# A change to a kernel

A Trainium2 kernel in raw Bass. Each change is traced through the code before it is run; then its result is given, and at the end why.

## The inputs

From the reference program:

~~~python
D_MODEL = 1024
BATCH = 1
SEQ = 512
DEPTH = 1
HEAD_DIM = 64
NSA_HEADS = 8
NSA_KV_GROUPS = 2
NSA_GROUP_SIZE = NSA_HEADS // NSA_KV_GROUPS
CMP_BLOCK = 32
CMP_STRIDE = 16
CMP_HIDDEN = 128
SEL_BLOCK = 64
SEL_TOP_N = 16
WINDOW = 512
Q_BLOCK = 128
FORCE_BONUS = 1.0e4
ROPE_THETA = 500000.0
ROPE_DIM = HEAD_DIM // 4
SGU_GROUPS = 4
SGU_CHUNK = 128
SGU_WIDTH = 512
SGU_GROUP_DIM = SGU_WIDTH // SGU_GROUPS
FFN_HIDDEN = -(-(8 * D_MODEL) // (3 * 256)) * 256
Q_WIDTH = NSA_HEADS * HEAD_DIM
KV_WIDTH = NSA_KV_GROUPS * HEAD_DIM
NSA_GATE_WIDTH = 3 * NSA_HEADS
MERGE_GATE_WIDTH = 2 * D_MODEL
IN_PROJ_WIDTH = Q_WIDTH + 6 * KV_WIDTH + NSA_GATE_WIDTH + 2 * SGU_WIDTH + MERGE_GATE_WIDTH
DEEPNORM_ALPHA = (2.0 * DEPTH) ** 0.25
DEEPNORM_BETA = (8.0 * DEPTH) ** -0.25
LN_EPS = 1e-5
NEG_INF = -1e30
kernel_name = "nsa_gmlp_hybrid_deepnorm"
~~~

The reference program's inputs, by name, type and shape:

~~~text
x: float32 [1, 512, 1024]
positions: int32 [1, 512]
w_in: float32 [1, 1024, 4376]
pe_ck: float32 [1, 32, 64]
w_ck1: float32 [1, 2048, 128]
w_ck2: float32 [1, 128, 64]
pe_cv: float32 [1, 32, 64]
w_cv1: float32 [1, 2048, 128]
w_cv2: float32 [1, 128, 64]
ln_sgu_g: float32 [1, 512]
ln_sgu_b: float32 [1, 512]
w_spatial: float32 [1, 4, 128, 128]
b_spatial: float32 [1, 4, 128]
w_branch_nsa: float32 [1, 512, 1024]
w_branch_sgu: float32 [1, 512, 1024]
w_out: float32 [1, 1024, 1024]
ln1_g: float32 [1, 1024]
ln1_b: float32 [1, 1024]
w_ffn_gate: float32 [1, 1024, 2816]
w_ffn_up: float32 [1, 1024, 2816]
w_ffn_down: float32 [1, 2816, 1024]
ln2_g: float32 [1, 1024]
ln2_b: float32 [1, 1024]
~~~

## The kernel

This version passes the check below. Parts that the changes do not touch are left out, as marked.

~~~python
def build_layer(nc, T):
    import math
    from contextlib import ExitStack
    import numpy as np
    import concourse.bass as bass
    from concourse import mybir
    fp32 = mybir.dt.float32
    f32r = mybir.dt.float32r
    i32 = mybir.dt.int32
    ALU = mybir.AluOpType
    ACT = mybir.ActivationFunctionType
    AX = mybir.AxisListType
    ds = bass.ds
    P = 128
    SEQ, D = T["x"].shape[1:]
    MT = SEQ // P
    KD = D // P
    DH = 64
    G, R = 2, 4
    PAIRS = R
    NCB = 31
    NB = 32
    STRIDE, BLOCK = 16, 32
    SG = 512
    F = T["w_ffn_gate"].shape[2]
    FT = F // P
    HALF = 8
    SCALE = DH ** -0.5
    NEG = -1e30
    ALPHA = 2.0 ** 0.25
    EPS = 1e-5
    GATE_W = 3 * G * R
    C_Q, C_KVA, C_KVB = 0, 512, 1024
    N_KVB = 2 * P + GATE_W
    C_U = C_KVB + N_KVB
    C_V = C_U + SG
    C_MERGE = C_V + SG
    U_Q, U_KVA, U_KVB, U_V, U_U = 0, 2, 4, 6, 8
    U_CK, U_MERGE0, U_CV, U_MERGE1 = 10, 11, 12, 13
    U_FILL0 = 14
    N_MERGE = 2 * D // 256
    U_BRANCH = U_FILL0 + N_MERGE - 2
    U_OUT = U_BRANCH + 4
    U_FFN = U_OUT + 4
    U_DOWN = U_FFN + FT
    N_DOWN = FT // 2
    TILE_ORDER = (0, 1, 3, 2)
    FILL_SHARE = {0: 1.0, 1: 1.1, 2: 1.0, 3: 1.1, -1: 0.95}
    FILL_BRANCH = (2.75, 1.75, 2.2)
    FILL_FIRST = 3
    BIAS_COLS = 704
    x_d = T["x"][0].rearrange("(m p) c -> p m c", p=P)
    out_d = T["out"][0].rearrange("(m p) c -> p m c", p=P)
    w_in_d = T["w_in"][0].rearrange("(k p) n -> p k n", p=P)
    ck1_d = T["w_ck1"][0].rearrange("(j p) h -> p j h", p=P)
    cv1_d = T["w_cv1"][0].rearrange("(j p) h -> p j h", p=P)
    nsa_d = T["w_branch_nsa"][0].rearrange("(g k d) n -> g d k n", g=G, k=PAIRS)
# ... lines 58 to 62 left out
    def as_rows(v):
        return v.rearrange("n -> () n").broadcast_to([P, v.shape[0]])
    FREQ = [float(np.float32(500000.0 ** (-j / HALF))) for j in range(HALF)]
    MAGIC = 1.5 * 2.0 ** 23
# ... lines 67 to 69 left out
    PI_IN = 3.1415925
    with ExitStack() as ctx:
        def sb(name, shape, dt, scope=ctx):
            return scope.enter_context(nc.sbuf_tensor(name, shape, dt))
        def sem(name):
            return ctx.enter_context(nc.semaphore(name))
# ... lines 76 to 137 left out
        second = ExitStack()
        hid_sg = sb("hid_sg", [P, 2, SEQ], fp32, second)
        y = sb("y", [P, MT, D], fp32, second)
        lng = sb("lng", [P, 2, D], fp32, second)
        lnb = sb("lnb", [P, 2, D], fp32, second)
        stat = sb("stat", [P, MT, 2, 6], fp32, second)
        mv = sb("mv", [P, MT, 2], fp32, second)
        nrm = sb("nrm", [P, MT, 5], fp32, second)
        early = ExitStack()
        sb("fact_before", [P, FT - 8, SEQ], fp32, early)
        first_h = sb("first_h", [P, 2048], f32r, early)
        first_l = sb("first_l", [P, 2048], f32r, early)
        early.close()
# ... lines 151 to 176 left out
        def att(t, off, n):
            return t[:, off:off + n]
        def q_t(g):
            return att((ath, atl)[g], 0, 2048).rearrange("p (k s) -> p k s", k=PAIRS)
        def each_head(src):
            return src.rearrange("p (g k n) -> p g k n", g=G, k=1).broadcast_to([P, G, PAIRS, NB])
        def rows_of(g):
            return slice(DH * g, DH * g + DH)
        def k_t(t, br, g):
            return att(t, 2048 + 512 * (G * br + g), 512)
# ... lines 187 to 192 left out
        ah = xh[:, :, :].rearrange("p (r f) s -> p r f s", f=2)
        al = xl[:, :, :].rearrange("p (r f) s -> p r f s", f=2)
        ps = ctx.enter_context(nc.psum_tensor("ps", [P, 8, 512], fp32))
        PT0, O0, M0 = 2, 4, 6
        def ring(t, slot):
            return t[slot][:, :] if t is stage else t[:, slot, :]
        def w4(t, slot, n=512):
            return ring(t, slot)[:, 0:4 * n].rearrange("p (k n) -> p k n", k=4)
        def w8(t, slot):
            return ring(t, slot).rearrange("p (k n) -> p k n", k=8)
        def w2d(t, slot):
            return ring(t, slot).rearrange("p (f n) -> p f n", f=2)
        def w16(t, slot):
            return ring(t, slot).rearrange("p (j h) -> p j h", j=16)
        LATE = (96, -96)
        def arrived(u):
            if u < U_FILL0:
                return u % 2, 32 * (u // 2)
            if u <= U_BRANCH:
                return 0, 32 * (U_FILL0 // 2 - 1) + 32 * (u - U_FILL0 + 1)
            return u % 2, 32 * (u // 2) + LATE[u % 2]
# ... lines 214 to 223 left out
        pool_step, dve_step = sem("pool_step"), sem("dve_step")
# ... lines 225 to 248 left out
        o_top, o_end, vz_zero, vs_ok = sem("o_top"), sem("o_end"), sem("vz_zero"), sem("vs_ok")
        st_done, st_hi, st_lo = sem("st_done"), sem("st_hi"), sem("st_lo")
        sig_ok = sem("sig_ok")
        br_done, br_prod = sem("br_done"), sem("br_prod")
        mg_ok, mg_hi, mg_lo = sem("mg_ok"), sem("mg_hi"), sem("mg_lo")
        x2_arrived, ln_arrived = sem("x2_arrived"), sem("ln_arrived")
        var_ok, sq_ok, centred, scaled = sem("var_ok"), sem("sq_ok"), sem("centred"), sem("scaled")
        h_ok = [sem("h_ok0"), sem("h_ok1")]
        ht_done, ht_hi, ht_lo = sem("ht_done"), sem("ht_hi"), sem("ht_lo")
        ffn_half, silu_ok, fact_ok = sem("ffn_half"), sem("silu_ok"), sem("fact_ok")
        a_hi, a_lo = sem("a_hi"), sem("a_lo")
        rows_out = sem("rows_out")
        stored = sem("stored")
        block = ctx.enter_context(nc.Block())
        STEPS = [(qt, g, pr, br) for qt in TILE_ORDER for g in range(G) for pr in range(2) for br in range(3)]
        N_STEPS = len(STEPS)
        SOFT_STEPS = [a for a in range(N_STEPS) if STEPS[a][3] < 2]
        SOFT = {a: s for s, a in enumerate(SOFT_STEPS)}
        PT_BANKS = [1 - pr if br == 2 else (qt + 2) // 2 for qt, g, pr, br in STEPS]
        PT_BEFORE = [sum(PT_BANKS[:a]) for a in range(N_STEPS + 1)]
        N_FILL = N_MERGE - 2
        PIECES = N_FILL * 2 * KD
        share = [FILL_SHARE[STEPS[i][0] if i < N_STEPS else -1] * FILL_BRANCH[i % 3] for i in range(N_STEPS + 3)]
        FILL_AT = [FILL_FIRST + round((PIECES - FILL_FIRST) * sum(share[:i]) / sum(share)) for i in range(N_STEPS + 4)]
        def fills_done(i):
            return FILL_AT[i] // KD
        QUARTERS = [[] for _ in range(N_STEPS + 3)]
        for v in range(N_FILL - 1):
            end = next(i for i in range(N_STEPS + 3) if fills_done(i + 1) >= 2 * v + 2)
            for quarter in range(4):
                at = end - end % 3 + 2 + 3 * (quarter // 2)
                QUARTERS[min(at, N_STEPS + 2)].append((U_FILL0 + v + 2, quarter))
        class Steps:
            def __init__(self, eng, s):
                self.eng, self.s, self.n = eng, s, 0
            def __call__(self, ins):
                ins.then_inc(self.s, 1)
                self.n = self.n + 1
                self.eng.wait_ge(self.s, self.n)
        @block.sync
        def _(sp):
            def load(u, slot, parts, lo=None):
                sp.wait_ge(w_lo, u - 1 if lo is None else lo)
                for dst, src in parts:
                    sp.dma_start(dst, src).then_inc(w_arrived[slot], 16)
            def rows4(d, slot, kh, col, n):
                s = w4(stage, slot, n)
                return [(s[:, 2 * i:2 * i + 2, :], d[:, 4 * kh + 2 * i:4 * kh + 2 * i + 2, ds(col, n)])
                        for i in range(2)]
            def rows8(d, slot, col):
                s = w8(stage, slot)
                return [(s[:, 4 * i:4 * i + 4, :], d[:, 4 * i:4 * i + 4, ds(col, 256)]) for i in range(2)]
            for k in range(KD):
                sp.dma_start(x_sb[:, :, P * k:P * k + P], x_d[:, :, P * k:P * k + P]).then_inc(x_arrived[k], 16)
                sp.dma_start(w4(stage, k // 4)[:, k % 4, :], w_in_d[:, k, C_Q:C_Q + 512]).then_inc(q_arrived[k], 16)
            smalls = [(pos_i[:, :], T["positions"][0].rearrange("(m p) -> p m", p=P)),
                      (pe_in[:, 0, :], T["pe_ck"][0].rearrange("(j a) d -> j (a d)", a=2)),
# ... lines 306 to 310 left out
            for dst, src in smalls:
                sp.dma_start(dst, src, allow_slow_non_contiguous=True).then_inc(small_arrived, 16)
            for kh in range(2):
                load(U_KVA + kh, kh, rows4(w_in_d, kh, kh, C_KVA, 512))
# ... lines 315 to 319 left out
            def rows16(d, slot):
                s = w16(stage, slot)
                return [(s[:, 8 * i:8 * i + 8, :], d[:, 8 * i:8 * i + 8, :]) for i in range(2)]
# ... lines 323 to 329 left out
            def nsa_rows(col):
                s = w4(stage, 0)
                return [(s[DH * g:DH * g + DH, :, :], nsa_d[g][:, :, ds(col, 512)]) for g in range(G)]
            load(U_BRANCH, 0, nsa_rows(0), U_BRANCH)
            sp.wait_ge(pv_done, N_STEPS)
            load(U_BRANCH + 1, 1, rows4(sgu_d, 1, 0, 0, 512))
            load(U_BRANCH + 2, 0, nsa_rows(512))
            load(U_BRANCH + 3, 1, rows4(sgu_d, 1, 0, 512, 512))
            sp.wait_ge(o_end, PAIRS)
            sp.dma_start(y[:, :, :], x_d).then_inc(x2_arrived, 16)
            with sp.Fori(0, 2) as c:
                for kh in range(2):
                    load(2 * c + U_OUT + kh, kh, rows4(wout_d, kh, kh, 512 * c, 512))
            sp.wait_ge(mg_lo, KD)
            for i, (g_, b_) in enumerate((("ln1_g", "ln1_b"), ("ln2_g", "ln2_b"))):
                sp.dma_start(lng[:, i, :], as_rows(T[g_][0])).then_inc(ln_arrived, 16)
                sp.dma_start(lnb[:, i, :], as_rows(T[b_][0])).then_inc(ln_arrived, 16)
            with sp.Fori(0, FT // 2) as i:
                load(2 * i + U_FFN, 0, rows8(gate_d, 0, 256 * i))
                load(2 * i + U_FFN + 1, 1, rows8(up_d, 1, 256 * i))
            def down(j, slot):
                s = w2d(stage, slot)
                load(U_DOWN + j, slot, [(s[:, f:f + 1, :], down_d[:, ds(2 * j + f, 1), :]) for f in range(2)])
            with sp.Fori(0, N_DOWN // 2) as i:
                for b in range(2):
                    down(2 * i + b, b)
            if N_DOWN % 2:
                down(N_DOWN - 1, (N_DOWN - 1) % 2)
            for m in range(MT):
                for h in h_ok:
                    sp.wait_ge(h, MT + m + 1)
                sp.dma_start(out_d[:, m, :], y[:, m, :]).then_inc(stored, 16)
            sp.wait_ge(stored, 16 * MT)
        @block.gpsimd
        def _(pool):
            step = Steps(pool, pool_step)
            step(pool.memset(ident[:, :], 0.0))
            pool.affine_select(out=ident[:, :], in_=ident[:, :], compare_op=ALU.not_equal, fill=1.0, base=0,
                               pattern=[[-1, P]], channel_multiplier=1).then_inc(ident_ready, 1)
# ... lines 369 to 399 left out
            def rotate(src, dst, heads):
                t = [rope_t[:, i, :, 0:heads, :] for i in range(4)]
                x1, x2 = src[..., 0:HALF], src[..., HALF:2 * HALF]
                sn, cs = [trig[:, i, :, :].rearrange("p m (h j) -> p m h j", h=1).broadcast_to([P, MT, heads, HALF])
                          for i in range(2)]
                pool.tensor_tensor(t[0], x1, cs, ALU.mult).then_inc(pool_step, 1)
                pool.tensor_tensor(t[1], x2, sn, ALU.mult).then_inc(pool_step, 1)
                pool.tensor_tensor(t[2], x2, cs, ALU.mult).then_inc(pool_step, 1)
                pool.tensor_tensor(t[3], x1, sn, ALU.mult).then_inc(pool_step, 1)
                step.n += 4
                pool.wait_ge(pool_step, step.n)
                return t
# ... lines 412 to 426 left out
            step(pool.tensor_tensor(k[..., 0:HALF], t[0], t[1], ALU.subtract))
            pool.tensor_tensor(k[..., HALF:2 * HALF], t[2], t[3], ALU.add).then_inc(roped, 1)
            pool.wait_ge(pe_ok, 1)
            for c, tok in ((0, tok_k), (1, tok_v)):
                step(pool.memset(flat[:, c, :, :, NCB:NB], 0.0))
                pool.wait_ge(tok, 4)
                for g in range(G):
                    src = tok2[:, c, g, :].rearrange("p (n j) -> p j n", j=8)
# ... lines 435 to 441 left out
                pool.tensor_tensor(flatl[:, c, :], src, flath[:, c, :].bitcast(fp32),
                                   ALU.subtract).then_inc(flat_ok, 1)
            pool.wait_ge(vln_ok, MT)
            pool.memset(vz[:, :, :, :, :].rearrange("p a b c d -> p (a b c d)").bitcast(fp32), 0.0).then_inc(vz_zero, 1)
            pool.wait_ge(w_lo, U_MERGE1 + 1)
            for br, v in ((0, kva[:, :, 3 * P:4 * P]), (1, kvb[:, :, P:2 * P])):
                for g in range(G):
# ... lines 449 to 451 left out
                    pool.tensor_tensor(v_t[:, br, :, g, 1 - g, :], src, hi.bitcast(fp32),
                                       ALU.subtract).then_inc(vs_ok, 1)
            for i in range(N_STEPS + 3):
                if i - 1 in SOFT:
# ... lines 456 to 460 left out
                if i % 12 == 2 and 14 <= i < N_STEPS:
                    n = i // 12
                    qt = TILE_ORDER[n - 1]
                    pool.wait_ge(o_top, PAIRS * n)
                    pool.tensor_tensor(otl[:, :, P * qt:P * qt + P], otop[:, :, :], obot[:, :, :],
                                       ALU.add).then_inc(o_lo, 1)
            for k in range(2 * MT):
                ln, m = divmod(k, MT)
                pool.wait_ge(scaled, k + 1)
                pool.tensor_tensor(y[:, m, BIAS_COLS:D], y[:, m, BIAS_COLS:D], lnb[:, ln, BIAS_COLS:D],
                                   ALU.add).then_inc(h_ok[1], 1)
        @block.scalar
        def _(act):
            def split(u, slot, n=2048):
                came, count = arrived(u)
                act.wait_ge(w_arrived[came], count)
                act.wait_ge(w_used, u - 1)
                act.copy(wh[:, slot, 0:n], stage[came][:, 0:n]).then_inc(w_hi, 1)
            def late_split(u, slot):
                act.wait_ge(w_arrived[slot], 16 * (u - slot) + LATE[slot])
                act.wait_ge(w_used, u - 1)
                act.copy(wh[:, slot, :], stage[slot][:, :]).then_inc(w_hi, 1)
            def hi(dst, src):
                return act.copy(dst, src)
# ... lines 485 to 490 left out
            def chunk(u, c, dst, n, n_next=2048, both=True):
                split(u + 2, 0, n_next)
                for m in (0, 2):
                    act.wait_ge(rows_done, 3 * c + m + 1)
                    act.copy(dst[:, m, :], ps[:, m, 0:n]).then_inc(raw_act, 1)
                if both:
                    split(u + 3, 1, n_next)
# ... lines 498 to 510 left out
            def operand_hi(t):
                act.wait_ge(tr_done, t + 1)
                bank = ps[:, 4 + t % 4, :]
                if t < 4:
                    for shifted in range(2):
                        for g in range(G):
                            of, to = rows_of(g), rows_of(g ^ shifted)
                            hi(k_t(ath, t - 2, g)[to, :], bank[of, :]).then_inc(op_hi, 1)
                else:
                    for h in range(2):
                        r = rows_of(h)
                        act.mul(q_t((t - 4) // 2)[r, 2 * (t % 2) + h, :], bank[r, :], -SCALE).then_inc(op_hi, 1)
            split(U_U + 1, 1)
            for t in range(2, 6):
# ... lines 525 to 538 left out
            def take_merge(f, u, second):
                if second:
                    act.wait_ge(w_used, u + 1)
                else:
                    act.wait_ge(merge_half, f // 2 + 1)
                if f == 4:
                    act.wait_ge(vs_ok, 2)
                if f == 12:
                    act.wait_ge(vs_ok, 4)
                act.copy(merge[:, f, :], ps[:, M0 + f % 2, :]).then_inc(merge_out, 1)
            def hidden(c, u):
                act.wait_ge(w_used, u + 1)
                act.activation(hid[:, c, :], ps[0:G * NB, 4 + c, 0:P], ACT.Silu).then_inc(hid_ok, 1)
            def hidden_hi(c):
                act.wait_ge(hid_tr, c + 1)
                src = ps[:, 2 + c, 256:256 + G * NB]
                if c == 0:
                    hi(hidh[:, :], src).then_inc(hid_hi, 1)
                else:
                    hi(hvh[:, :, :, :], each_head(src)).then_inc(hid_hi, 1)
# ... lines 559 to 591 left out
            def take_o(w):
                qt, g, pr, _ = STEPS[3 * w]
                r, other = slice(DH * g, DH * g + DH), slice(DH - DH * g, P - DH * g)
                act.wait_ge(pv_done, 3 * w + 3)
                if w >= PAIRS:
                    act.wait_ge(o_lo, w // PAIRS)
                act.copy(obot[r, 2 * pr:2 * pr + 2, :],
                         ps[other, O0 + w % 2, 0:2 * P].rearrange("p (k t) -> p k t", k=2)).then_inc(o_hi, 1)
                hi(oth[r, 2 * pr:2 * pr + 2, P * qt:P * qt + P],
                   ps[r, O0 + w % 2, 0:2 * P].rearrange("p (k t) -> p k t", k=2)).then_inc(o_hi, 1)
            f_out = 0
            act.wait_ge(mix_done, 4)
            for i in range(N_STEPS + 3):
# ... lines 605 to 618 left out
                for u, quarter in QUARTERS[i]:
# ... lines 620 to 623 left out
                    last = act.copy(wh[:, u % 2, part], stage[0][:, part])
                    last.then_inc(quarter_hi if quarter < 3 else w_hi, 1)
                if i in SOFT:
                    a = SOFT[i]
# ... lines 628 to 651 left out
            def split_to(dst, u, slot, used):
                act.wait_ge(w_arrived[slot], arrived(u)[1])
                act.wait_ge(w_used, used)
                act.copy(dst, stage[slot][:, :]).then_inc(w_hi, 1)
            late_split(U_OUT + 2, 0)
            late_split(U_OUT + 3, 1)
            split_to(first_h[:, :], U_FFN, 0, U_BRANCH)
            def root(k):
                m = k % MT
                act.wait_ge(var_ok, k + 1)
                act.activation(nrm[:, m, 1:2], nrm[:, m, 0:1], ACT.Sqrt).then_inc(sq_ok, 1)
                act.activation(y[:, m, :], y[:, m, :], ACT.Identity, bias=nrm[:, m, 4:5]).then_inc(centred, 1)
            def ht_hi_of(m):
                act.wait_ge(ht_done, m + 1)
                hi(hth[:, :, P * m:P * m + P],
                   ps[:, 4 + 2 * (m % 2):6 + 2 * (m % 2), :].rearrange("p b (k t) -> p (b k) t", k=4)).then_inc(ht_hi, 1)
            root(0)
            root(1)
            ht_hi_of(0)
            root(2)
            ht_hi_of(1)
            late_split(U_FFN + 1, 1)
            root(3)
            ht_hi_of(2)
            ht_hi_of(3)
            def ffn(i):
                u = 2 * i + U_FFN
                for f in range(2):
                    if f == 0:
                        act.wait_ge(ffn_half, 2 * i + 1)
                    else:
                        act.wait_ge(w_used, u + 1)
                    act.activation(hid_sg[:, f, :], ps[:, f, :], ACT.Silu).then_inc(silu_ok, 1)
                late_split(u + 2, 0)
                late_split(u + 3, 1)
                act.wait_ge(fact_ok, 2 * i + 2)
            def tiles_hi(j, slot):
                act.copy(ah[:, slot, :, :], fact[:, ds(2 * j, 2), :]).then_inc(a_hi, 1)
            with act.Fori(0, FT // 2 - 1) as i:
                ffn(i)
# ... lines 692 to 707 left out
        def _(dve):
            step = Steps(dve, dve_step)
            def split(u, slot, n=2048):
                dve.wait_ge(w_hi, u + 1)
                dve.tensor_tensor(wl[:, slot, 0:n], stage[slot][:, 0:n], wh[:, slot, 0:n].bitcast(fp32),
                                  ALU.subtract).then_inc(w_lo, 1)
            def fill_split(u):
                dve.wait_ge(w_hi, u + 1)
                dve.tensor_tensor(wl[:, u % 2, :], stage[0][:, :], wh[:, u % 2, :].bitcast(fp32),
                                  ALU.subtract).then_inc(w_lo, 1)
            def lo(dst, src, h):
                return dve.tensor_tensor(dst, src, h.bitcast(fp32), ALU.subtract)
# ... lines 720 to 728 left out
            def chunk(u, c, dst, n, n_next=2048, both=True):
                split(u + 2, 0, n_next)
                dve.wait_ge(rows_done, 3 * c + 2)
                dve.tensor_copy(dst[:, 1, :], ps[:, 1, 0:n]).then_inc(raw_dve, 1)
                dve.wait_ge(w_used, u + 2)
                dve.tensor_copy(dst[:, 3, :], ps[:, 3, 0:n]).then_inc(raw_dve, 1)
                if both:
                    split(u + 3, 1, n_next)
# ... lines 737 to 772 left out
            def normalise_v():
                dve.wait_ge(vsq_ok, 1)
                step(dve.reciprocal(vrs[:, 2, :], vrs[:, 1, :]))
                step(dve.tensor_tensor(vrs[:, 3, :], vrs[:, 2, :], vrs[:, 2, :], ALU.mult))
                step(dve.tensor_tensor(vrs[:, 3, :], vrs[:, 3, :], vrs[:, 0, :], ALU.mult))
                step(dve.tensor_scalar(vrs[:, 3, :], vrs[:, 3, :], -0.5, 1.5, ALU.mult, ALU.add))
                step(dve.tensor_tensor(vrs[:, 3, :], vrs[:, 3, :], vrs[:, 2, :], ALU.mult))
                for m in range(MT):
                    step(dve.scalar_tensor_tensor(out=v_raw[:, m, :], in0=v_raw[:, m, :], scalar=vmv[:, m, 0:1],
                                                  in1=ln_g[:, :], op0=ALU.subtract, op1=ALU.mult))
                    dve.scalar_tensor_tensor(out=v_raw[:, m, :], in0=v_raw[:, m, :], scalar=vrs[:, 3, m:m + 1],
                                             in1=ln_b[:, :], op0=ALU.mult, op1=ALU.add).then_inc(vln_ok, 1)
            def hidden_lo(c):
                dve.wait_ge(hid_hi, c + 1)
                src = ps[:, 2 + c, 256:256 + G * NB]
                if c == 0:
                    lo(hidl[:, :], src, hidh[:, :]).then_inc(hid_lo, 1)
                else:
                    lo(hvl[:, :, :, :], each_head(src), hvh[:, :, :, :]).then_inc(hid_lo, 1)
# ... lines 792 to 822 left out
            def per_row(v):
                return v.rearrange("p (r n) -> p r n", n=1).broadcast_to([P, G * MT * PAIRS, NB])
# ... lines 825 to 834 left out
            def weigh_cmp():
                dve.wait_ge(sc_exp, 1)
                step(dve.tensor_reduce(csum_f, rows, AX.X, ALU.add))
                step(dve.reciprocal(csum_f, csum_f))
                step(dve.tensor_tensor(csum, csum, any_block[:, :].rearrange(
                    "p (g m k) -> p g m k", g=1, k=1).broadcast_to([P, G, MT, PAIRS]), ALU.mult))
                dve.wait_ge(gates_ok, 1)
                for g in range(G):
                    step(dve.tensor_tensor(csum[:, g], csum[:, g], gates[:, :, g, :, 0], ALU.mult))
                dve.tensor_tensor(rows, rows, per_row(csum_f), ALU.mult).then_inc(pcmp_ok, 1)
            def norm_prob(i):
                a = SOFT[i]
                qt, g, pr, br = STEPS[i]
                n = P * (qt + 1)
                dve.wait_ge(s_exp, 2 * a + 2)
                step(dve.reciprocal(rinv[:, a % 2, :], rsum[:, a % 2, :]))
                dve.tensor_tensor(rinv[:, a % 2, :], rinv[:, a % 2, :], gates[:, qt, g, 2 * pr:2 * pr + 2, 1 + br],
                                  ALU.mult).then_inc(rinv_ok, 1)
                dve.wait_ge(rinv_ok, a + 1)
                dve.tensor_scalar(prob[:, a % 2, 0, 0:n], prob[:, a % 2, 0, 0:n], rinv[:, a % 2, 0:1],
                                  None, ALU.mult).then_inc(p_ok[0], 1)
            def lo_prob(a):
                n = 2 * P * (STEPS[a][0] + 1)
                for b in range(PT_BANKS[a]):
                    dve.wait_ge(pt_hi, PT_BEFORE[a] + b + 1)
                    part = slice(512 * b, min(512 * b + 512, n))
                    if STEPS[a][3] == 2:
                        lo(pcl[:, :], ps[:, PT0, 0:P], pch[:, :]).then_inc(pt_lo, 1)
                    else:
                        lo(ptl[:, part], ps[:, PT0 + b, 0:part.stop - part.start], pth[:, part]).then_inc(pt_lo, 1)
            def lo_quarter(u, quarter):
                if quarter < 3:
                    dve.wait_ge(quarter_hi, 6 + 3 * (u - U_FILL0 - 2) + quarter + 1)
                else:
                    dve.wait_ge(w_hi, u + 1)
                part = slice(512 * quarter, 512 * quarter + 512)
                last = lo(wl[:, u % 2, part], stage[0][:, part], wh[:, u % 2, part])
                if quarter == 3:
                    last.then_inc(w_lo, 1)
            for i in range(N_STEPS + 3):
# ... lines 875 to 893 left out
                if i >= 5 and i % 3 == 2:
# ... lines 895 to 900 left out
                    if qt == TILE_ORDER[-1]:
                        dve.wait_ge(o_top, w + 1)
                        dve.tensor_tensor(otl[r, 2 * pr:2 * pr + 2, P * qt:P * qt + P], otop[r, 2 * pr:2 * pr + 2, :],
                                          obot[r, 2 * pr:2 * pr + 2, :], ALU.add).then_inc(o_end, 1)
            for u, quarter in QUARTERS[N_STEPS + 2]:
                lo_quarter(u, quarter)
# ... lines 907 to 910 left out
            with dve.Fori(0, 2) as c:
# ... lines 912 to 920 left out
                for f in range(4):
# ... lines 922 to 927 left out
                    dve.wait_ge(br_prod, 8 * c + 4 + f + 1)
                    dve.tensor_tensor(gn, gn, gt, ALU.add).then_inc(mg_ok, 1)
                    dve.wait_ge(mg_hi, 4 * c + f + 1)
                    dve.tensor_tensor(xl[:, ds(4 * c + f, 1), :], gn, xh[:, ds(4 * c + f, 1), :].bitcast(fp32),
                                      ALU.subtract).then_inc(mg_lo, 1)
                split(2 * c + U_BRANCH + 3, 1)
            def split_to(dst, src_h, u, slot):
                dve.wait_ge(w_hi, u + 1)
                lo(dst, stage[slot][:, :], src_h).then_inc(w_lo, 1)
            def moments(m, half):
                return dve.bn_stats(stat[:, m, half, :], y[:, m, 512 * half:512 * half + 512])
            def add_rows(m, half, bank):
                ym = y[:, m, 512 * half:512 * half + 512]
                return dve.scalar_tensor_tensor(out=ym, in0=ym, scalar=ALPHA, in1=ps[:, bank, :], op0=ALU.mult,
                                                op1=ALU.add)
            def variance(m):
                step(dve.bn_aggr(mv[:, m, :], stat[:, m, :, :].rearrange("p a b -> p (a b)")))
                dve.tensor_scalar(nrm[:, m, 4:5], mv[:, m, 0:1], -1.0, None, ALU.mult)
                dve.tensor_scalar(nrm[:, m, 0:1], mv[:, m, 1:2], EPS, None, ALU.add).then_inc(var_ok, 1)
            def norm(k):
                ln, m = divmod(k, MT)
                n = nrm[:, m, :]
                dve.wait_ge(sq_ok, k + 1)
                step(dve.reciprocal(n[:, 2:3], n[:, 1:2]))
                step(dve.scalar_tensor_tensor(out=n[:, 3:4], in0=n[:, 2:3], scalar=n[:, 0:1], in1=n[:, 2:3],
                                              op0=ALU.mult, op1=ALU.mult))
                step(dve.tensor_scalar(n[:, 3:4], n[:, 3:4], -0.5, 1.5, ALU.mult, ALU.add))
                step(dve.tensor_tensor(n[:, 3:4], n[:, 3:4], n[:, 2:3], ALU.mult))
                dve.wait_ge(centred, k + 1)
                dve.scalar_tensor_tensor(out=y[:, m, :], in0=y[:, m, :], scalar=n[:, 3:4], in1=lng[:, ln, :],
                                         op0=ALU.mult, op1=ALU.mult).then_inc(scaled, 1)
                dve.wait_ge(scaled, k + 1)
                dve.tensor_tensor(y[:, m, 0:BIAS_COLS], y[:, m, 0:BIAS_COLS], lnb[:, ln, 0:BIAS_COLS],
                                  ALU.add).then_inc(h_ok[0], 1)
            def ht_lo_of(m):
                dve.wait_ge(ht_hi, m + 1)
                lo(htl[:, :, P * m:P * m + P],
                   ps[:, 4 + 2 * (m % 2):6 + 2 * (m % 2), :].rearrange("p b (k t) -> p (b k) t", k=4),
                   hth[:, :, P * m:P * m + P]).then_inc(ht_lo, 1)
            dve.wait_ge(x2_arrived, 16)
            split(U_OUT + 2, 0)
            for m in range(MT):
                if m < 3:
                    dve.wait_ge(rows_done, 15 + m + 1)
                else:
                    dve.wait_ge(w_used, U_OUT + 2)
                add_rows(m, 0, m).then_inc(mg_lo, 1)
            split(U_OUT + 3, 1)
            dve.wait_ge(mg_lo, KD + MT)
            for m in range(MT):
                moments(m, 0)
            split_to(first_l[:, :], first_h[:, :], U_FFN, 0)
            dve.wait_ge(ln_arrived, 64)
            for m in range(MT):
                if m < 3:
                    dve.wait_ge(rows_done, 18 + m + 1)
                else:
                    dve.wait_ge(w_used, U_FFN)
                add_rows(m, 1, m).then_inc(mg_lo, 1)
                dve.wait_ge(mg_lo, KD + MT + m + 1)
                step(moments(m, 1))
                variance(m)
                if m == 2:
                    ht_lo_of(0)
                    ht_lo_of(1)
                if m == 3:
                    split(U_FFN + 1, 1)
                norm(m)
            ht_lo_of(2)
            ht_lo_of(3)
            def ffn(i):
                u = 2 * i + U_FFN
                split(u + 2, 0)
                for f in range(2):
                    dve.wait_ge(silu_ok, 2 * i + f + 1)
                    if f == 0:
                        dve.wait_ge(ffn_half, 2 * i + 2)
                    else:
                        dve.wait_ge(w_used, u + 2)
                    dve.tensor_tensor(fact[:, ds(2 * i + f, 1), :], hid_sg[:, f:f + 1, :], ps[:, 2 + f:3 + f, :],
                                      ALU.mult).then_inc(fact_ok, 1)
                split(u + 3, 1)
            def tiles_lo(j, slot):
                dve.wait_ge(a_hi, j + 1)
                dve.tensor_tensor(al[:, slot, :, :], fact[:, ds(2 * j, 2), :], ah[:, slot, :, :].bitcast(fp32),
                                  ALU.subtract).then_inc(a_lo, 1)
            with dve.Fori(0, FT // 2 - 1) as i:
                ffn(i)
# ... lines 1016 to 1022 left out
            split(U_DOWN + N_DOWN - 3, 0)
            tiles_lo(N_DOWN - 3, 0)
            split_to(late_l, late_h, U_DOWN + N_DOWN - 2, 1)
            tiles_lo(N_DOWN - 2, 2)
            tiles_lo(N_DOWN - 1, 3)
            split_to(wl[:, 1, :], wh[:, 1, :], U_DOWN + N_DOWN - 1, 0)
            for m in range(MT):
                for half in range(2):
                    dve.wait_ge(rows_out, 2 * m + half + 1)
                    step(add_rows(m, half, 2 * m + half))
                    step(moments(m, half))
                variance(m)
                norm(MT + m)
        @block.tensor
        def _(pe):
            def one_pass(i, out, sh, sl, mh, ml, start, stop):
                return pe.matmul(out, (sh, sh, sl)[i], (mh, ml, mh)[i], start=start and i == 0, stop=stop and i == 2)
            def mm3(*product):
                return [one_pass(i, *product) for i in range(3)][-1]
            def mm2(out, stationary, mh, ml, start, stop):
                pe.matmul(out, stationary, mh, start=start, stop=False)
                return pe.matmul(out, stationary, ml, start=False, stop=stop)
            def transpose(out, in_, k=P):
                return pe.transpose(out, in_, ident[0:k, 0:k])
            def x_tile(k):
                pe.wait_ge(x_arrived[k], 16)
                if k >= 4:
                    pe.wait_ge(xt_lo, k - 3)
                for m in range(MT):
                    last = transpose(ps[:, 4 + k % 4, P * m:P * m + P], x_sb[:, m, P * k:P * k + P])
                last.then_inc(xt_done, 1)
            pe.wait_ge(ident_ready, 1)
            x_tile(0)
            for k in range(KD):
# ... lines 1057 to 1069 left out
                if k % 4 == 3:
                    last.then_inc(w_used, 1)
            def tokens(u, lh, ll, n, before, after=None):
                for kh in range(2):
                    pe.wait_ge(w_lo, u + kh + 1)
# ... lines 1075 to 1088 left out
            def bank_free(c):
                def before(kh, m):
                    if kh == 0 and m is not None:
                        pe.wait_ge(raw_dve if m % 2 else raw_act, 2 * (c - 1) + m // 2 + 1)
                return before
# ... lines 1094 to 1117 left out
            def operands(kh, m):
                for t in ((0, 1), (2,), (3,), (4,), (5,), (6,), (7,), ())[MT * kh + m]:
                    operand(t)
            tokens(U_U, xh, xl, SG, bank_free(4), operands)
            def merge_piece(u, piece, f):
                half, k = piece // KD, piece % KD
                if piece == 0:
                    pe.wait_ge(w_lo, u + 1)
                if k == 0 and f >= 2:
                    pe.wait_ge(merge_out, f - 1)
                col = slice(P * half, P * half + P)
                last = mm3(ps[:, M0 + half, :], w8(wh, u % 2)[:, k, col], w8(wl, u % 2)[:, k, col],
                           xh[:, k, :], xl[:, k, :], k == 0, k == KD - 1)
                if k == KD - 1:
                    last.then_inc(w_used if half else merge_half, 1)
            def compress(c, u):
                pe.wait_ge(w_lo, u + 1)
                pe.wait_ge(flat_ok, c + 1)
                for j in range(16):
                    cols = slice(G * NB * j, G * NB * (j + 1))
                    last = mm3(ps[0:G * NB, 4 + c, 0:P], flath[:, c, cols], flatl[:, c, cols],
                               w16(wh, u % 2)[:, j, :], w16(wl, u % 2)[:, j, :], j == 0, j == 15)
                last.then_inc(w_used, 1)
            def hidden_transposed(c):
                pe.wait_ge(hid_ok, c + 1)
                transpose(ps[:, 2 + c, 256:256 + G * NB], hid[:, c, :], G * NB).then_inc(hid_tr, 1)
# ... lines 1144 to 1194 left out
            def fill(until):
                nonlocal piece
                while piece < until:
                    merge_piece(U_FILL0 + piece // (2 * KD), piece % (2 * KD), 4 + piece // KD)
                    piece += 1
# ... lines 1200 to 1278 left out
            def before(kh, m):
                if m is None:
                    pe.wait_ge(mg_lo, 4 * kh + 4)
            tokens(U_OUT, xh, xl, 512, before)
            def h_transposed(m):
                for h in h_ok:
                    pe.wait_ge(h, m + 1)
                if m >= 2:
                    pe.wait_ge(ht_lo, m - 1)
                for k in range(KD):
                    last = transpose(ps[:, 4 + 2 * (m % 2) + k // 4, P * (k % 4):P * (k % 4) + P],
                                     y[:, m, P * k:P * k + P])
                last.then_inc(ht_done, 1)
            def last_rows(m, kh):
                tok = slice(P * m, P * m + P)
                if kh == 0:
                    pe.wait_ge(mg_lo, KD + m + 1)
                for k in range(4):
                    last = mm3(ps[:, m, :], xh[:, 4 * kh + k, tok], xl[:, 4 * kh + k, tok], w4(wh, kh)[:, k, :],
                               w4(wl, kh)[:, k, :], kh == 0 and k == 0, kh == 1 and k == 3)
                if m == MT - 1:
                    last.then_inc(w_used, 1)
                elif kh == 1:
                    last.then_inc(rows_done, 1)
# ... lines 1303 to 1313 left out
            last_rows(3, 1)
            def ffn_tile(b, f, gh, gl, tok=slice(0, SEQ)):
                for k in range(KD):
                    col = slice(P * f, P * f + P)
                    last = mm3(ps[:, 2 * b + f, tok], gh[:, k, col], gl[:, k, col], hth[:, k, tok], htl[:, k, tok],
                               k == 0, k == KD - 1)
                return last
            views = [tuple(t[:, :].rearrange("p (k n) -> p k n", k=8) for t in (first_h, first_l)),
                     (w8(wh, 1), w8(wl, 1))]
            h_transposed_at = {(0, 1): 2, (1, 1): 3}
            pe.wait_ge(ht_lo, 2)
            for half in range(2):
                tok = slice(SEQ // 2 * half, SEQ // 2 * half + SEQ // 2)
                for b, (gh, gl) in enumerate(views):
                    if half == 0:
                        pe.wait_ge(w_lo, U_FFN + b + 1)
                        pe.wait_ge(mg_lo, KD + MT + 2 * b + 2)
                    elif b == 0:
                        pe.wait_ge(ht_lo, MT)
# ... lines 1333 to 1339 left out
            with pe.Fori(1, FT // 2) as i:
                for b in range(2):
                    pe.wait_ge(w_lo, 2 * i + U_FFN + b + 1)
                    for f in range(2):
                        ffn_tile(b, f, w8(wh, b), w8(wl, b)).then_inc(w_used if f else ffn_half, 1)
                pe.wait_ge(silu_ok, 2 * i + 2)
            def down(m, half, f, ring, dh, dl, start, stop):
                tok = slice(P * m, P * m + P)
                c = slice(512 * half, 512 * half + 512)
                return mm3(ps[:, 2 * m + half, :], ah[:, ring, f, tok], al[:, ring, f, tok], dh[:, f, c], dl[:, f, c],
                           start, stop)
            def down_unit(j, slot, start=False):
                pe.wait_ge(w_lo, U_DOWN + 1 + j)
                pe.wait_ge(a_lo, j + 1)
                for m in ((2, 3, 0, 1) if start else range(MT)):
                    if start and m == 0:
                        pe.wait_ge(fact_ok, FT)
                    for f in range(2):
                        for half in range(2):
                            last = down(m, half, f, slot, w2d(wh, slot), w2d(wl, slot), start and f == 0, False)
                last.then_inc(w_used, 1)
            down_unit(0, 0, True)
            down_unit(1, 1)
            with pe.Fori(1, (N_DOWN - 3) // 2) as i:
                for b in range(2):
                    down_unit(2 * i + b, b)
            late = ((0, w2d(wh, 0), w2d(wl, 0)),
                    (2, late_h.rearrange("p (f n) -> p f n", f=2), late_l.rearrange("p (f n) -> p f n", f=2)),
                    (3, w2d(wh, 1), w2d(wl, 1)))
            for m in range(MT):
                order = ([(half, j) for half in range(2) for j in range(3)] if m else
                         [(half, j) for j in range(3) for half in range(2)])
                for half, j in order:
                    ring, dh, dl = late[j]
                    if m == 0 and half == 0:
                        pe.wait_ge(w_lo, U_DOWN + N_DOWN - 2 + j)
                        pe.wait_ge(a_lo, N_DOWN - 2 + j)
                    for f in range(2):
                        last = down(m, half, f, ring, dh, dl, False, j == 2 and f == 1)
                    if j == 2:
                        last.then_inc(rows_out, 1)
_INS = ["x", "positions", "w_in", "pe_ck", "w_ck1", "w_ck2", "pe_cv", "w_cv1", "w_cv2", "ln_sgu_g", "ln_sgu_b",
        "w_spatial", "b_spatial", "w_branch_nsa", "w_branch_sgu", "w_out", "ln1_g", "ln1_b", "w_ffn_gate",
        "w_ffn_up", "w_ffn_down", "ln2_g", "ln2_b"]
def kernel(**inputs):
    import numpy as np
    import concourse.bacc as bacc
    from concourse import mybir
# ... lines 1388 to 1390 left out
    for name in _INS:
        a = np.ascontiguousarray(inputs[name])
        arrays[f"in_{name}"] = a
        tensors[name] = nc.dram_tensor(f"in_{name}", a.shape, mybir.dt.from_np(a.dtype), kind="ExternalInput").ap()
    tensors["out"] = nc.dram_tensor("out", inputs["x"].shape, mybir.dt.float32, kind="ExternalOutput").ap()
# ... lines 1396 to 1399 left out
~~~

## The check

Each version is built for the chip and then run in the instruction-level simulator with its race detector on. The run must end, and the outputs must be finite and agree with the reference within bounds. A version can fail by a data race, a semaphore race, a deadlock, NaN or inf, wrong values, a read of memory that it has not written, or a refusal by the build. The simulator fills memory that was never written with NaN and refuses most reads of bytes that still belong to an earlier tile.

## Change 1, to the kernel above

~~~diff
--- before.py
+++ after.py
@@ -48,7 +48,6 @@
     FILL_SHARE = {0: 1.0, 1: 1.1, 2: 1.0, 3: 1.1, -1: 0.95}
     FILL_BRANCH = (2.75, 1.75, 2.2)
     FILL_FIRST = 3
-    BIAS_COLS = 704
     x_d = T["x"][0].rearrange("(m p) c -> p m c", p=P)
     out_d = T["out"][0].rearrange("(m p) c -> p m c", p=P)
     w_in_d = T["w_in"][0].rearrange("(k p) n -> p k n", p=P)
@@ -252,7 +251,7 @@
         br_done, br_prod = sem("br_done"), sem("br_prod")
         mg_ok, mg_hi, mg_lo = sem("mg_ok"), sem("mg_hi"), sem("mg_lo")
         x2_arrived, ln_arrived = sem("x2_arrived"), sem("ln_arrived")
-        var_ok, sq_ok, centred, scaled = sem("var_ok"), sem("sq_ok"), sem("centred"), sem("scaled")
+        var_ok, sq_ok = sem("var_ok"), sem("sq_ok")
         h_ok = [sem("h_ok0"), sem("h_ok1")]
         ht_done, ht_hi, ht_lo = sem("ht_done"), sem("ht_hi"), sem("ht_lo")
         ffn_half, silu_ok, fact_ok = sem("ffn_half"), sem("silu_ok"), sem("fact_ok")
@@ -281,9 +280,11 @@
         class Steps:
             def __init__(self, eng, s):
                 self.eng, self.s, self.n = eng, s, 0
-            def __call__(self, ins):
+            def later(self, ins):
                 ins.then_inc(self.s, 1)
                 self.n = self.n + 1
+            def __call__(self, ins):
+                self.later(ins)
                 self.eng.wait_ge(self.s, self.n)
         @block.sync
         def _(sp):
@@ -355,11 +356,16 @@
                     down(2 * i + b, b)
             if N_DOWN % 2:
                 down(N_DOWN - 1, (N_DOWN - 1) % 2)
-            for m in range(MT):
+            for m in range(MT - 1):
                 for h in h_ok:
                     sp.wait_ge(h, MT + m + 1)
                 sp.dma_start(out_d[:, m, :], y[:, m, :]).then_inc(stored, 16)
-            sp.wait_ge(stored, 16 * MT)
+            m = MT - 1
+            for half in range(2):
+                c = slice(512 * half, 512 * half + 512)
+                sp.wait_ge(h_ok[half], MT + m + 1)
+                sp.dma_start(out_d[:, m, c], y[:, m, c]).then_inc(stored, 16)
+            sp.wait_ge(stored, 16 * (MT + 1))
         @block.gpsimd
         def _(pool):
             step = Steps(pool, pool_step)
@@ -464,11 +470,6 @@
                     pool.wait_ge(o_top, PAIRS * n)
                     pool.tensor_tensor(otl[:, :, P * qt:P * qt + P], otop[:, :, :], obot[:, :, :],
                                        ALU.add).then_inc(o_lo, 1)
-            for k in range(2 * MT):
-                ln, m = divmod(k, MT)
-                pool.wait_ge(scaled, k + 1)
-                pool.tensor_tensor(y[:, m, BIAS_COLS:D], y[:, m, BIAS_COLS:D], lnb[:, ln, BIAS_COLS:D],
-                                   ALU.add).then_inc(h_ok[1], 1)
         @block.scalar
         def _(act):
             def split(u, slot, n=2048):
@@ -660,7 +661,6 @@
                 m = k % MT
                 act.wait_ge(var_ok, k + 1)
                 act.activation(nrm[:, m, 1:2], nrm[:, m, 0:1], ACT.Sqrt).then_inc(sq_ok, 1)
-                act.activation(y[:, m, :], y[:, m, :], ACT.Identity, bias=nrm[:, m, 4:5]).then_inc(centred, 1)
             def ht_hi_of(m):
                 act.wait_ge(ht_done, m + 1)
                 hi(hth[:, :, P * m:P * m + P],
@@ -670,8 +670,8 @@
             ht_hi_of(0)
             root(2)
             ht_hi_of(1)
+            root(3)
             late_split(U_FFN + 1, 1)
-            root(3)
             ht_hi_of(2)
             ht_hi_of(3)
             def ffn(i):
@@ -940,25 +940,36 @@
                 ym = y[:, m, 512 * half:512 * half + 512]
                 return dve.scalar_tensor_tensor(out=ym, in0=ym, scalar=ALPHA, in1=ps[:, bank, :], op0=ALU.mult,
                                                 op1=ALU.add)
-            def variance(m):
-                step(dve.bn_aggr(mv[:, m, :], stat[:, m, :, :].rearrange("p a b -> p (a b)")))
-                dve.tensor_scalar(nrm[:, m, 4:5], mv[:, m, 0:1], -1.0, None, ALU.mult)
+            def variance(m, groups=None):
+                groups = stat[:, m, :, :] if groups is None else groups
+                step(dve.bn_aggr(mv[:, m, :], groups.rearrange("p a b -> p (a b)")))
                 dve.tensor_scalar(nrm[:, m, 0:1], mv[:, m, 1:2], EPS, None, ALU.add).then_inc(var_ok, 1)
             def norm(k):
                 ln, m = divmod(k, MT)
-                n = nrm[:, m, :]
+                v, root, r, t = [nrm[:, m, c:c + 1] for c in range(4)]
+                def centre(quarter):
+                    c = slice(256 * quarter, 256 * quarter + 256)
+                    step.later(dve.scalar_tensor_tensor(out=y[:, m, c], in0=y[:, m, c], scalar=mv[:, m, 0:1],
+                                                        in1=lng[:, ln, c], op0=ALU.subtract, op1=ALU.mult))
+                centre(0)
                 dve.wait_ge(sq_ok, k + 1)
-                step(dve.reciprocal(n[:, 2:3], n[:, 1:2]))
-                step(dve.scalar_tensor_tensor(out=n[:, 3:4], in0=n[:, 2:3], scalar=n[:, 0:1], in1=n[:, 2:3],
-                                              op0=ALU.mult, op1=ALU.mult))
-                step(dve.tensor_scalar(n[:, 3:4], n[:, 3:4], -0.5, 1.5, ALU.mult, ALU.add))
-                step(dve.tensor_tensor(n[:, 3:4], n[:, 3:4], n[:, 2:3], ALU.mult))
-                dve.wait_ge(centred, k + 1)
-                dve.scalar_tensor_tensor(out=y[:, m, :], in0=y[:, m, :], scalar=n[:, 3:4], in1=lng[:, ln, :],
-                                         op0=ALU.mult, op1=ALU.mult).then_inc(scaled, 1)
-                dve.wait_ge(scaled, k + 1)
-                dve.tensor_tensor(y[:, m, 0:BIAS_COLS], y[:, m, 0:BIAS_COLS], lnb[:, ln, 0:BIAS_COLS],
-                                  ALU.add).then_inc(h_ok[0], 1)
+                step.later(dve.reciprocal(r, root))
+                at = step.n
+                centre(1)
+                dve.wait_ge(dve_step, at)
+                step.later(dve.scalar_tensor_tensor(out=t, in0=r, scalar=v, in1=r, op0=ALU.mult, op1=ALU.mult))
+                at = step.n
+                centre(2)
+                dve.wait_ge(dve_step, at)
+                step.later(dve.tensor_scalar(t, t, -0.5, 1.5, ALU.mult, ALU.add))
+                at = step.n
+                centre(3)
+                dve.wait_ge(dve_step, at)
+                step(dve.tensor_tensor(t, t, r, ALU.mult))
+                for half in range(2):
+                    c = slice(512 * half, 512 * half + 512)
+                    dve.scalar_tensor_tensor(out=y[:, m, c], in0=y[:, m, c], scalar=t, in1=lnb[:, ln, c],
+                                             op0=ALU.mult, op1=ALU.add).then_inc(h_ok[half], 1)
             def ht_lo_of(m):
                 dve.wait_ge(ht_hi, m + 1)
                 lo(htl[:, :, P * m:P * m + P],
@@ -972,10 +983,9 @@
                 else:
                     dve.wait_ge(w_used, U_OUT + 2)
                 add_rows(m, 0, m).then_inc(mg_lo, 1)
+                dve.wait_ge(mg_lo, KD + m + 1)
+                moments(m, 0)
             split(U_OUT + 3, 1)
-            dve.wait_ge(mg_lo, KD + MT)
-            for m in range(MT):
-                moments(m, 0)
             split_to(first_l[:, :], first_h[:, :], U_FFN, 0)
             dve.wait_ge(ln_arrived, 64)
             for m in range(MT):
@@ -987,12 +997,10 @@
                 dve.wait_ge(mg_lo, KD + MT + m + 1)
                 step(moments(m, 1))
                 variance(m)
-                if m == 2:
-                    ht_lo_of(0)
-                    ht_lo_of(1)
-                if m == 3:
-                    split(U_FFN + 1, 1)
                 norm(m)
+                if 1 <= m < 3:
+                    ht_lo_of(m - 1)
+            split(U_FFN + 1, 1)
             ht_lo_of(2)
             ht_lo_of(3)
             def ffn(i):
@@ -1320,7 +1328,7 @@
                 return last
             views = [tuple(t[:, :].rearrange("p (k n) -> p k n", k=8) for t in (first_h, first_l)),
                      (w8(wh, 1), w8(wl, 1))]
-            h_transposed_at = {(0, 1): 2, (1, 1): 3}
+            h_transposed_at = {(0, 1): 2, (1, 0): 3}
             pe.wait_ge(ht_lo, 2)
             for half in range(2):
                 tok = slice(SEQ // 2 * half, SEQ // 2 * half + SEQ // 2)
~~~

### Trace

1. Hunks in order.
   - `BIAS_COLS` goes; semaphores `centred` and `scaled` go.
   - `Steps` gains `later`, which increments without waiting.
   - SP stores tiles 0 to 2 of `y` whole and tile 3 in two 512-column halves; final wait is `16 * (MT + 1)`.
   - Pool loses its bias loop, which raised `h_ok[1]`.
   - ACT `root` loses the Identity pass over `y`; `root(3)` moves ahead of `late_split(U_FFN + 1, 1)`.
   - DVE: `variance` drops `nrm` column 4; `norm` is rewritten with four `centre` quarters and two closing halves.
   - DVE: `moments(m, 0)` moves into the first add loop; `ht_lo_of(0)`, `ht_lo_of(1)` and `split(U_FFN + 1, 1)` move.
   - PE: `h_transposed_at` has key (1, 0) for tile 3 instead of (1, 1).

2. Does a removed name survive? `centred` was raised in `root` and awaited in `norm`; `scaled` was raised in `norm` and awaited there and by Pool. All printed uses go. `nrm[:, m, 4:5]` had one reader, the Identity bias, also gone. Left-out lines cannot be searched; the printed lines leave no dangling wait.

3. Stores. MT = 4, so SP issues 3 whole stores plus 2 halves: 5 × 16 = 80 = `16 * (MT + 1)`. Tile 0 waits for both `h_ok` at 5, tile 2 at 7, and the halves of tile 3 wait for `h_ok[0]` and `h_ok[1]` at 8. Each norm raises each semaphore once, eight norms give 8. Does the half-0 store overlap DVE's half-1 write? Columns 0 to 511 against 512 to 1023 are disjoint. `stored` is awaited only at its full total, so the Trainium skill's warning on intermediate DMA counts does not bite.

4. First add loop. After merging, `mg_lo` stands at KD = 8. Trip m = 0 raises it to 9, and the new `dve.wait_ge(mg_lo, KD + m + 1)` waits for 9 before `moments(0, 0)` reads those columns; m = 2 waits for 11, m = 3 for 12. So the same-engine read-after-write, which the Trainium skill's VectorE page says DRAIN alone does not protect, has its semaphore. PE's `last_rows(m, 0)` may then overwrite bank m, but `moments` reads SBUF `y`, not PSUM. `stat` is written slightly earlier than before, after `rows_done` 16 and `mg_lo` 9; SP fills the neighbouring `lng`/`lnb` already at `mg_lo` 8. The exact address of older tensors is left out.

5. Second add loop. `add_rows(m, 1)` raises `mg_lo` to KD + MT + m + 1 and DVE waits for it. `step(moments(m, 1))` waits on an instruction after `moments(m, 0)` on the FIFO Vector queue, so both halves of `stat` are in place for `bn_aggr`, and both reads of `y` are over before `centre` overwrites it. `bn_aggr` is itself a waited step, so `mv[:, m, 0:1]` is ready as the scalar of `centre(0)`.

6. `norm` by count. Let `step.n` be N on entry. `centre(0)` makes N+1. `wait_ge(sq_ok, k + 1)` follows ACT's Sqrt, which itself waited for `var_ok`, so `v` (column 0) and `root` (column 1) are complete. Reciprocal is N+2 = at; `centre(1)` N+3; wait N+2. The product into `t` is N+4; `centre(2)` N+5; wait N+4. The in-place `tensor_scalar` is N+6; `centre(3)` N+7; wait N+6. The last multiply is N+8 and waits for N+8.

7. Can a centre's increment meet a wait meant for the statistic? Can N+3 arrive before N+2? The Trainium skill says the ScalarE and VectorE queues are strict FIFO, and all `dve_step` increments here come from DVE, so value N+2 includes the reciprocal. The final N+8 covers all four centres as well as `t`, hence each closing half reads finished `y` and finished `t`. That closes the read-after-write in `scalar=t` and `in0=y[:, m, c]`.

8. Values. `op0=ALU.subtract` gives y − mean, as in `normalise_v`, then × gain. `t` becomes r(1.5 − 0.5·v·r²), one Newton step on 1/root. The close is `* t + lnb`, giving the same LayerNorm. Quarters cover 4 × 256 = 1024 columns, halves 2 × 512. `lng`, `lnb` have `wait_ge(ln_arrived, 64)`. All operands are SBUF on partition 0, so the VectorE page's different-quadrant hang does not apply.

9. Can the earlier `ht_lo_of(0)` deadlock? DVE at the end of m = 1 awaits `ht_hi` 1. ACT reaches `ht_hi_of(0)` after `root(1)`, whose `var_ok` 2 was raised before `norm(1)`. It awaits `ht_done` 1 from PE `h_transposed(0)`, which needs both `h_ok` at 1. PE's order around it is partly left out, but `pe.wait_ge(ht_lo, 2)` shows transposes 0 and 1 precede that point, and printed `last_rows` waits only on `mg_lo` up to KD + MT there, with `w_lo` from splits already issued. At m = 2, `ht_lo_of(1)` needs `root(2)` (`var_ok` 3, raised) and `h_transposed(1)` (`h_ok` 2, raised by `norm(1)`). No cycle.

10. Tail of that phase. DVE m = 3 waits `w_used` U_FFN from `last_rows(3, 1)`; `norm(3)` waits `sq_ok` 4; ACT does `root(3)` straight after `ht_hi_of(1)`. Then `late_split(U_FFN + 1, 1)` raises `w_hi`, and DVE's `split(U_FFN + 1, 1)` after `norm(3)` waits for U_FFN + 2. Neither stands behind the transposes of tiles 2 and 3.

11. `h_transposed_at`. Is key (1, 0) half 1, tile 0, after the `ht_lo` MT wait? With old key (1, 1) read as (half, b), transpose 3 would have come after `elif b == 0: pe.wait_ge(ht_lo, MT)`, a deadlock in passing code. So the key reads as (b, f) in half 0; the using lines are left out. Transpose 3 then moves one tile earlier, still in half 0. It awaits `h_ok` 4 and `ht_lo` 2. DVE supplies `h_ok` 4 in `norm(3)`, before `split`, `ht_lo_of(2)` and `ht_lo_of(3)`. Banks 6 and 7 were freed by `ht_lo` 2, banks 4 and 5 by `ht_lo` 1.

12. `htl` is written earlier, before `rows_done` 21. `last_rows(3, 1)` was already unordered with that write and reads the same `xh`, `xl`, `wh`, `wl` arrays, so an overlap is not indicated. Final LayerNorm: `step(add_rows)` and `step(moments)` wait each, then `norm(MT + m)` as in step 6; `mv` and `nrm` reuse follows waited steps of the first pass.

13. Nothing found fails. The riskiest new accesses are the closing halves reading `t` and the unwaited centres; `step(dve.tensor_tensor(t, t, r, ALU.mult))` closes both. Residual doubt lies in left-out PE order and addresses. The forecast is a pass.

Verdict before the run: it passes the check (chance of passing: 88 in 100).

### Result

The version passed the check. It also gave the right result on a Trainium2 chip.

## Why change 1 passed

A near version produced NaN or inf:

~~~text
NonfiniteError: dt.float32@nrm_set+2:[[20, 128], [1, 1]]_scaled_and_biased has 9 nonfinite elements, 7.03125%
~~~

From that version to this one (the hunks that bear on the fault; 8 others are left out):

~~~diff
--- before.py
+++ after.py
@@ -658,13 +658,8 @@
             late_split(U_OUT + 3, 1)
             split_to(first_h[:, :], U_FFN, 0, U_BRANCH)
-            newton = Steps(act, act_step)
             def root(k):
                 m = k % MT
-                v, r0, t, rstd = [nrm[:, m, c:c + 1] for c in range(4)]
                 act.wait_ge(var_ok, k + 1)
-                newton(act.activation(t, r0, ACT.Copy, scale=r0))
-                newton(act.activation(t, t, ACT.Copy, scale=v))
-                newton(act.activation(t, t, ACT.Copy, bias=1.5, scale=-0.5))
-                act.activation(rstd, t, ACT.Copy, scale=r0).then_inc(rstd_ok, 1)
+                act.activation(nrm[:, m, 1:2], nrm[:, m, 0:1], ACT.Sqrt).then_inc(sq_ok, 1)
             def ht_hi_of(m):
                 act.wait_ge(ht_done, m + 1)
@@ -949,14 +944,30 @@
                 groups = stat[:, m, :, :] if groups is None else groups
                 step(dve.bn_aggr(mv[:, m, :], groups.rearrange("p a b -> p (a b)")))
-                dve.tensor_scalar(nrm[:, m, 0:1], mv[:, m, 1:2], EPS, None, ALU.add)
-                dve.tensor_scalar(nrm[:, m, 1:2], mv[:, m, 1:2], EPS, 2.0, ALU.add, ALU.mult).then_inc(var_ok, 1)
+                dve.tensor_scalar(nrm[:, m, 0:1], mv[:, m, 1:2], EPS, None, ALU.add).then_inc(var_ok, 1)
             def norm(k):
                 ln, m = divmod(k, MT)
-                step(dve.scalar_tensor_tensor(out=y[:, m, :], in0=y[:, m, :], scalar=mv[:, m, 0:1], in1=lng[:, ln, :],
-                                              op0=ALU.subtract, op1=ALU.mult))
-                dve.wait_ge(rstd_ok, k + 1)
+                v, root, r, t = [nrm[:, m, c:c + 1] for c in range(4)]
+                def centre(quarter):
+                    c = slice(256 * quarter, 256 * quarter + 256)
+                    step.later(dve.scalar_tensor_tensor(out=y[:, m, c], in0=y[:, m, c], scalar=mv[:, m, 0:1],
+                                                        in1=lng[:, ln, c], op0=ALU.subtract, op1=ALU.mult))
+                centre(0)
+                dve.wait_ge(sq_ok, k + 1)
+                step.later(dve.reciprocal(r, root))
+                at = step.n
+                centre(1)
+                dve.wait_ge(dve_step, at)
+                step.later(dve.scalar_tensor_tensor(out=t, in0=r, scalar=v, in1=r, op0=ALU.mult, op1=ALU.mult))
+                at = step.n
+                centre(2)
+                dve.wait_ge(dve_step, at)
+                step.later(dve.tensor_scalar(t, t, -0.5, 1.5, ALU.mult, ALU.add))
+                at = step.n
+                centre(3)
+                dve.wait_ge(dve_step, at)
+                step(dve.tensor_tensor(t, t, r, ALU.mult))
                 for half in range(2):
                     c = slice(512 * half, 512 * half + 512)
-                    dve.scalar_tensor_tensor(out=y[:, m, c], in0=y[:, m, c], scalar=nrm[:, m, 3:4], in1=lnb[:, ln, c],
+                    dve.scalar_tensor_tensor(out=y[:, m, c], in0=y[:, m, c], scalar=t, in1=lnb[:, ln, c],
                                              op0=ALU.mult, op1=ALU.add).then_inc(h_ok[half], 1)
             def ht_lo_of(m):
~~~

The easiest break is the rewritten `norm`: `centre` uses `step.later`, with no wait, while a four-link chain updates `r` and `t`. Each of the first three links is followed by `dve.wait_ge(dve_step, at)`, at N+2, N+4 and N+6. `step(dve.tensor_tensor(t, t, r, ALU.mult))` then waits for N+8, reached only when all four centres and `t` are done. The Trainium skill says DRAIN does not make a same-engine read-after-write safe; these waits do.

The near version differs in the seed. It wrote column 1 as `EPS, 2.0, ALU.add, ALU.mult`, that is 2(var+EPS), and ScalarE ran one Newton step from it: r0(1.5 − 0.5·v·r0²), so products growing as v³ and v⁴. One step from such a seed is not 1/sqrt. The message names `nrm` at offset 2 with row 20: tile 0, column 2, the near version's `t`. Nine of 128 partitions are nonfinite, so the column was not simply unwritten. Likely a wrong first norm inflated the rows and a product overflowed in the second; the message names neither pass nor instruction. Here `ACT.Sqrt` and `step.later(dve.reciprocal(r, root))` give the seed, so the step only refines it. The rule, that a Newton seed must lie near the root, is arithmetic on the code.

The trace in hindsight. The forecast was right. Steps 6 to 8 decided it: the recount gives N+1 to N+8, with waits at N+2, N+4, N+6 and N+8, and the Newton step starts from 1/root. Steps 9, 11 and 12 leaned on left-out lines: the tensor order before `pe.wait_ge(ht_lo, 2)`, the reading of the `h_transposed_at` key as (b, f), and where `htl` lies. The passing run settles those doubts for the checker; the chip run gave the right result. Step 8 named the Newton formula but did not single out the seed as the numerical risk.

To carry over. When a normalisation's Newton step is rescheduled or moved to another engine, check both that each link waits for the previous one and that the seed already approximates 1/sqrt of the variance.
